# A change to a kernel

A Trainium2 kernel in raw Bass. Each change is traced through the code before it is run; then its result is given, and at the end why.

## The inputs

From the reference program:

~~~python
D_MODEL = 1024
BATCH = 1
SEQ = 2048
DEPTH = 2
CHUNK = 64
N_A_LAYERS = DEPTH // 2
N_B_LAYERS = DEPTH - N_A_LAYERS
RET_HEADS = 4
RET_QK_DIM = D_MODEL // RET_HEADS
RET_V_DIM = 2 * RET_QK_DIM
RET_WIDTH = RET_HEADS * RET_V_DIM
SWA_HEADS = 16
SWA_KV_HEADS = 2
SWA_GROUP = SWA_HEADS // SWA_KV_HEADS
SWA_HEAD_DIM = 64
SWA_WIDTH = SWA_HEADS * SWA_HEAD_DIM
WINDOW = 128
WINDOW_CHUNKS = WINDOW // CHUNK
ROPE_THETA = 10000.0
EPS = 1e-6
NEG_INF = -1e30
kernel_name = "yoco_retention_swa_sink_hybrid"
_drawn_inputs = setup_inputs
def setup_inputs(seed: int = 0) -> dict:
    key = jax.random.key(seed)
    ks = jax.random.split(key, 12)
    f32 = jnp.float32
    x = jax.random.normal(ks[0], (BATCH, SEQ, D_MODEL), f32)
    ret_norm = 1.0 + 0.02 * jax.random.normal(ks[1], (N_A_LAYERS, D_MODEL), f32)
    ret_w_in = jax.random.normal(ks[2], (N_A_LAYERS, D_MODEL, 2 * D_MODEL + 2 * RET_WIDTH), f32) * D_MODEL ** -0.5
    ret_w_out = jax.random.normal(ks[3], (N_A_LAYERS, RET_WIDTH, D_MODEL), f32) * RET_WIDTH ** -0.5
    kv_norm = 1.0 + 0.02 * jax.random.normal(ks[4], (D_MODEL,), f32)
    w_kv = jax.random.normal(ks[5], (D_MODEL, 2 * SWA_KV_HEADS * SWA_HEAD_DIM), f32) * D_MODEL ** -0.5
    swa_norm = 1.0 + 0.02 * jax.random.normal(ks[6], (N_B_LAYERS, D_MODEL), f32)
    swa_w_in = jax.random.normal(ks[7], (N_B_LAYERS, D_MODEL, 2 * SWA_WIDTH), f32) * D_MODEL ** -0.5
    swa_sinks = 2.0 + jax.random.normal(ks[8], (N_B_LAYERS, SWA_HEADS), f32)
    swa_w_out = jax.random.normal(ks[9], (N_B_LAYERS, SWA_WIDTH, D_MODEL), f32) * SWA_WIDTH ** -0.5
    final_norm = 1.0 + 0.02 * jax.random.normal(ks[10], (D_MODEL,), f32)
    return {"x": x, "ret_norm": ret_norm, "ret_w_in": ret_w_in, "ret_w_out": ret_w_out,
            "kv_norm": kv_norm, "w_kv": w_kv, "swa_norm": swa_norm, "swa_w_in": swa_w_in,
            "swa_sinks": swa_sinks, "swa_w_out": swa_w_out, "final_norm": final_norm}
def setup_inputs(seed=0):
    import zlib
    import numpy as np
    out = dict(_drawn_inputs(seed))
    spreads = {}
    factors = {'kv_norm': 8.0, 'swa_norm': 8.0, 'swa_sinks': 8.0, 'final_norm': 2.923}
    for name, (base, spread) in spreads.items():
        noise = np.random.default_rng([zlib.crc32(name.encode()), seed]).standard_normal(out[name].shape)
        drawn = base * np.exp(spread * noise) if base else spread * noise
        out[name] = __import__('jax').numpy.asarray(drawn.astype(out[name].dtype))
    for name, factor in factors.items():
        out[name] = (out[name] * factor).astype(out[name].dtype)
    return out
~~~

## The kernel

This version passes the check below. Parts that the changes do not touch are left out, as marked.

~~~python
from contextlib import ExitStack
import numpy as np
import concourse.bass as bass
from concourse import mybir
F32 = mybir.dt.float32
F32R = mybir.dt.float32r
I32 = mybir.dt.int32
ALU = mybir.AluOpType
ACT = mybir.ActivationFunctionType
AX_X = mybir.AxisListType.X
P = 128
SEQ, D = 2048, 1024
BT = 512
BLOCKS = SEQ // BT
TT = BT // P
KT = D // P
HEADS, DK, DV = 4, 256, 512
RC = 256
SH, SKV, SD = 16, 2, 64
CH = 64
NCH = BT // CH
EPS = 1e-6
X_ORDER = (4, 5, 6, 7, 0, 1, 2, 3)
NEG = -1e30
CHUNK = 2048
HEAD_CHUNKS = 8
POST_CHUNKS = 14
KV, Q0, Q1, O0 = 0, 1, 5, 10
GATE_CHUNK = [3, 3, 4, 4, 7, 7, 8, 9]
HALF_CHUNKS = (8, 9)
STEP_CHUNK = {0: 6, 3: 7, 7: 8, 10: 9, 12: 10, 15: 11}
BLOCK_CHUNKS = HEADS * HEAD_CHUNKS + POST_CHUNKS
class Count:
    def __init__(self, sem, head=0, post=0, unit=1, credit=0):
        self.sem, self.head, self.post = sem, head, post
        self.unit, self.credit = unit, credit
        self.total = HEADS * head + post
class Place:
    def __init__(self, section, b=0, h=None):
        self.section, self.b, self.h = section, b, h
    def __call__(self, c, n):
        if self.section == "start":
            return n * c.unit
        base = c.credit + n
        if self.section == "post":
            base += HEADS * c.head
        assert base > 0
        value = self.b * (c.total * c.unit) + base * c.unit
        if self.section == "head" and c.head:
            value = value + self.h * (c.head * c.unit)
        return value
def build(nc, x, x_t, stream, rope_a, rope_b, mask, ident, ret_cols, gains, sinks, fnorm, out):
    with ExitStack() as ctx:
        def sb(name, shape, dt=F32):
            return ctx.enter_context(nc.sbuf_tensor(name, shape, dt))
        def count(name, **kw):
            return Count(ctx.enter_context(nc.semaphore(name)), **kw)
        ps = ctx.enter_context(nc.psum_tensor("ps", [P, 8, 512], F32))
# ... lines 59 to 62 left out
        split_w = nc.dram_tensor("split_w", [BLOCK_CHUNKS * P, 2, CHUNK], F32, kind="Internal").ap()
# ... lines 64 to 73 left out
        tri = sb("tri", [P, 2 * RC])
# ... lines 75 to 91 left out
        ors = sb("ors", [P, 4])
        oscale = sb("oscale", [P, 4])
        obias = sb("obias", [P, 4])
        mx = sb("mx", [P, 4])
        mxs = sb("mxs", [P, 4])
        nm = sb("nm", [P, 2, 4])
        sd = sb("sd", [P, 2, 4])
        esum = sb("esum", [P, 2, 4])
        esk = sb("esk", [P, 2, 4])
        den = sb("den", [P, 4])
        rinv = sb("rinv", [P, 4])
        junk = sb("junk", [P, 16])
        fr = sb("fr", [P, 12288], F32R)
        qhl = [fr[:, i * 1024:(i + 1) * 1024].rearrange("p (d t) -> p d t", d=2) for i in range(2)]
        khl = [fr[:, 2048 + i * 1024:2048 + (i + 1) * 1024].rearrange("p (d t) -> p d t", d=2) for i in range(2)]
        shl = [fr[:, 2048 + i * 1024:2048 + (i + 1) * 1024].rearrange("p (c k q) -> p c k q", c=2, k=2) for i in range(2)]
        kthl = [fr[:, 4096 + i * 1024:4096 + (i + 1) * 1024].rearrange("p (t d) -> p t d", t=TT) for i in range(2)]
        vhl = [fr[:, 6144 + i * 2048:6144 + (i + 1) * 2048].rearrange("p (t e) -> p t e", t=TT) for i in range(2)]
        ythl = [fr[:, 6144 + i * 2048:6144 + (i + 1) * 2048].rearrange("p (e t) -> p e t", e=4) for i in range(2)]
        rhl = [fr[:, 10240 + i * 1024:10240 + (i + 1) * 1024].rearrange("p (d e) -> p d e", d=2) for i in range(2)]
        y2hl = [fr[:, i * 4096:(i + 1) * 4096].rearrange("p (k t) -> p k t", k=KT) for i in range(2)]
        pthl = [fr[:, 8192 + i * 1024:8192 + (i + 1) * 1024].rearrange("p (a c) -> p a c", a=2) for i in range(2)]
        ff = sb("ff", [P, 10240])
        rot = ff[:, 0:1024].rearrange("p (d t) -> p d t", d=2)
        sinp = ff[:, 1024:2048].rearrange("p (d t) -> p d t", d=2)
        on = ff[:, 0:2048].rearrange("p (t e) -> p t e", t=TT)
        sg = ff[:, 2048:4096].rearrange("p (t e) -> p t e", t=TT)
        krot = ff[:, 4096:5120].rearrange("p (d t) -> p d t", d=2)
        smask = ff[:, 5120:6144].rearrange("p (c k) -> p c k", c=2)
        qt = ff[:, 0:4096].rearrange("p (i n f c) -> p i n f c", i=2, n=NCH, f=4)
        sgt = ff[:, 4096:8192].rearrange("p (f t) -> p f t", f=KT)
        probs = ff[:, 8192:9216].rearrange("p (a j k) -> p a j k", a=2, j=4)
        rrow = cosa[:, 0, :]
        rdiag = ff[:, 8704:9216].rearrange("p (t k) -> p t k", t=TT)
        qrot = ff[:, 9216:9728]
        qsin = ff[:, 9728:10240]
        fn = ff[:, 9216:10240]
        xt = ff[:, 0:4096].rearrange("p (k t) -> p k t", k=KT)
        held = ff[:, 0:2048].rearrange("p (f t) -> p f t", f=4)
        squares = ff[:, 4096:8192].rearrange("p (t d) -> p t d", t=TT)
        xtok = ff[:, 6144:10240].rearrange("p (t d) -> p t d", t=TT)
        consts = count("consts_loaded")
        inits = count("memory_initialised")
        mhalf_set = count("exponent_set")
# ... lines 136 to 163 left out
        rrow_mm = count("inverse_rms_row", post=1)
        rrow_done = count("inverse_rms_row_stored", post=1)
        rope_mul = count("rope_products", head=4)
        rope_rot = count("rope_rotated", head=4)
        q_hi = count("q_hi", head=1)
        q_lo = count("q_lo", head=1)
        k_hi = count("k_hi", head=1)
        k_lo = count("k_lo", head=1)
        v_mm = count("v_tile", head=3)
        v_hi = count("v_hi", head=4)
        v_lo = count("v_lo", head=4)
        kt_mm = count("k_transposed", head=1)
        kt_hi = count("kt_hi", head=1)
        kt_lo = count("kt_lo", head=1)
        s_mm = count("scores", head=2)
        s_masked = count("scores_masked", head=2)
        s_hi = count("s_hi", head=2)
        s_lo = count("s_lo", head=2)
        u_mm = count("state_update", head=2)
        a_new = count("state_new", head=2, credit=1)
        r_hi = count("r_hi", head=2)
        r_lo = count("r_lo", head=2)
        o_cross = count("o_cross_terms", head=1)
        o_mm = count("o_tile", head=4, credit=1)
        o_stat = count("o_stats", head=4)
        o_mv = count("o_mean_var", head=4)
        o_var1 = count("o_var_scaled", head=1)
        o_var = count("o_var", head=1)
        o_rstd = count("o_rstd", head=1)
        o_scale = count("o_scale", head=1)
        o_bias = count("o_bias", head=1)
# ... lines 195 to 244 left out
        INITS, CONSTS = 6, 4
        passed = ctx.enter_context(nc.semaphore("waits_passed"))
        block = ctx.enter_context(nc.Block())
        def chunk_view(c, kt):
            return [w[c % 2].rearrange("p (k n) -> p k n", k=kt) for w in (whi, wlo)]
        def chunk_gain(n):
            c = n - HEADS * HEAD_CHUNKS
            if c < 0 or c >= O0:
                return None
            if c == KV:
                return 1, 0, KT, CHUNK
            if c in (Q0, Q0 + 1, Q1, Q1 + 1):
                return 2, 4 * ((c - Q0) % 2), 4, CHUNK
            return 2, 0, KT, CHUNK // 2 if c in HALF_CHUNKS else CHUNK
# ... lines 259 to 261 left out
            def width(n):
                return CHUNK // 2 if n - HEADS * HEAD_CHUNKS in HALF_CHUNKS else CHUNK
            def raw_source(n):
                post = n - HEADS * HEAD_CHUNKS
                row = n - (post > HALF_CHUNKS[0])
                first = CHUNK // 2 if post == HALF_CHUNKS[1] else 0
                return stream[row * P:(row + 1) * P, first:first + width(n)]
            def store_chunk(n):
                sp.wait_ge(w_ready[n % 2].sem, 16 * (n // 2 + 1))
                sp.dma_start(split_w[n * P:(n + 1) * P, :, 0:width(n)],
                             whl[n % 2][:, :, 0:width(n)].bitcast(F32)).then_inc(w_stored[n % 2].sem, 16)
# ... lines 273 to 284 left out
            def load_split(at, c, src, width):
                sp.wait_ge(w_used.sem, at(w_used, c - 1))
                sp.dma_start(whl[c % 2][:, :, 0:width].bitcast(F32), src).then_inc(w_ready[c % 2].sem, 16)
# ... lines 288 to 306 left out
            def x_root(n):
                cols = slice(4, 16) if n else slice(0, 4)
                pool.wait_ge(xms_done.sem, n + 1)
                pool.tensor_tensor(xall[:, cols], xms[:, cols], mhalf[:, cols], ALU.pow).then_inc(xrstd_done.sem, 1)
            def h_root(at, n):
                pool.wait_ge(ms_done.sem, at(ms_done, n))
                pool.tensor_tensor(rstd[:, :], ms[:, :], mhalf[:, 0:4], ALU.pow).then_inc(rstd_done.sem, 1)
# ... lines 314 to 328 left out
            def o_root(at):
                pool.wait_ge(o_var.sem, at(o_var, 1))
                pool.tensor_tensor(ors[:, :], ov2[:, :], mhalf[:, 0:4], ALU.pow).then_inc(o_rstd.sem, 1)
# ... lines 332 to 359 left out
        def _(pe):
            def three(dst, lhs, rhs, start, stop):
                pe.matmul(dst, lhs[0], rhs[0], start=start, stop=False)
                pe.matmul(dst, lhs[0], rhs[1], start=False, stop=False)
                return pe.matmul(dst, lhs[1], rhs[0], start=False, stop=stop)
            def over_tokens(t, bank, c, width, xs, first_kt, kts, start, stop):
                w = chunk_view(c, kts)
                for k in range(kts):
                    tok = slice(t * P, (t + 1) * P)
                    mm = three(ps[:, bank, 0:width], [v[:, first_kt + k, tok] for v in xs],
                               [v[:, k, 0:width] for v in w], start and k == 0, stop and k == kts - 1)
                return mm
            xs = [xhi, xlo]
            def w_wait(at, c):
                pe.wait_ge(w_ready[c % 2].sem, at(w_ready[c % 2], c // 2 + 1))
            def next_rms_row(at, bank):
                pe.wait_ge(xdiag_done.sem, at(xdiag_done, 1))
                for t in range(TT):
                    mm = pe.matmul(ps[:, bank, t * P:(t + 1) * P], rdiag[:, t, :], idt[:, :], start=True, stop=True)
                mm.then_inc(xrow_mm.sem, 1)
            def one_block(b, first, last):
                def one_head(h, begin=False):
# ... lines 382 to 405 left out
                    mm.then_inc(w_used.sem, 1)
                    pe.wait_ge(rope_rot.sem, at(rope_rot, 4))
                    pe.wait_ge(h_add.sem, at(h_add, 0))
                    pe.wait_ge(h2_add.sem, at(h2_add, 0))
                    for t in range(TT):
                        for d in range(2):
                            n = 2 * t + d
                            tr = pe.transpose(ps[:, 6 + n // 4, (n % 4) * P:(n % 4 + 1) * P],
                                              krot[:, d, t * P:(t + 1) * P], idt[:, :])
                    tr.then_inc(kt_mm.sem, 1)
                    pe.wait_ge(q_lo.sem, at(q_lo, 1))
                    pe.wait_ge(k_lo.sem, at(k_lo, 1))
                    for c in range(2):
                        for k in range(2):
                            for d in range(2):
                                key, qry = slice((2 * c + k) * P, (2 * c + k + 1) * P), slice(c * RC, (c + 1) * RC)
                                mm = three(ps[:, 4 + c, k * RC:(k + 1) * RC], [v[:, d, key] for v in khl],
                                           [v[:, d, qry] for v in qhl], d == 0, d == 1)
                        mm.then_inc(s_mm.sem, 1)
                    w_wait(at, 4 - 1)
                    for t in range(TT):
                        mm = over_tokens(t, t, 3, DV, xs, 4, 4, False, True)
                        mm.then_inc(v_mm.sem if t < 3 else w_used.sem, 1)
                    def update(c, times=1):
                        for d in range(2):
                            for k in range(2):
                                t = 2 * c + k
                                mm = three(ps[:, 2 * c + d, :], [v[:, t, d * P:(d + 1) * P] for v in kthl],
                                           [v[:, t, :] for v in vhl], k == 0, k == 1)
                            if first and c == 0 and d == 0:
                                mm.then_inc(o_cross.sem, 1)
                        mm.then_inc(u_mm.sem, times)
                    def cross(t):
                        for d in range(2):
                            mm = three(ps[:, 4 + t, :], [v[:, d, t * P:(t + 1) * P] for v in qhl],
                                       [v[:, d, :] for v in rhl], d == 0, False)
                        return mm
                    def inner(t, alone=False):
                        c = t // 2
                        for k in range(t % 2 + 1):
                            mm = three(ps[:, 4 + t, :], [v[:, c, k, (t % 2) * P:(t % 2 + 1) * P] for v in shl],
                                       [v[:, 2 * c + k, :] for v in vhl], alone and k == 0, k == t % 2)
                        mm.then_inc(o_mm.sem, 1)
                    pe.wait_ge(kt_lo.sem, at(kt_lo, 1))
                    pe.wait_ge(v_lo.sem, at(v_lo, 2))
                    update(0, 2 if last else 1)
                    pe.wait_ge(r_lo.sem, at(r_lo, 1))
                    pe.wait_ge(s_lo.sem, at(s_lo, 2))
                    if not first:
                        cross(0)
                        cross(1).then_inc(o_cross.sem, 1)
                    inner(0, first)
                    inner(1, first)
                    pe.wait_ge(v_lo.sem, at(v_lo, 4))
                    if not last:
                        update(1)
# ... lines 462 to 465 left out
                    def transpose_y(t):
                        pe.wait_ge(y_done.sem, at(y_done, t + 1))
                        for e in range(4):
                            tr = pe.transpose(ps[:, 4 + t, e * P:(e + 1) * P], on[:, t, e * P:(e + 1) * P], idt[:, :])
                        tr.then_inc(yt_mm.sem, 1)
# ... lines 471 to 515 left out
                def query_tile(i, half, t):
                    mm = over_tokens(t, (4 if i == 0 else 0) + t, Q0 + half, BT, xs, 4 * half, 4, half == 0, half == 1)
                    if half == 1 and t < 3:
                        mm.then_inc(q2_mm.sem, 1)
                    elif t == 3:
                        mm.then_inc(w_used.sem, 1)
                def transpose_q(i, t):
                    pe.wait_ge(q2_rot.sem, at(q2_rot, 2 * (4 * i + t + 1)))
                    for f in range(4):
                        tr = pe.transpose(ps[:, (4 if i == 0 else 0) + t, f * P:(f + 1) * P],
                                          qrot[:, f * P:(f + 1) * P], idt[:, :])
                    tr.then_inc(q2_tr.sem, 1)
# ... lines 528 to 547 left out
                def gate_half(f, half):
                    c = GATE_CHUNK[f]
                    if half == 0 and GATE_CHUNK[f - 1] != c:
                        w_wait(at, c)
                    width = CHUNK // 2 if c in HALF_CHUNKS else CHUNK
                    w = [v[c % 2][:, 0:width].rearrange("p (k n) -> p k n", k=KT) for v in (whi, wlo)]
                    col = 0 if c in HALF_CHUNKS else (f % 2) * P
                    for k in range(4 * half, 4 * half + 4):
                        mm = three(ps[:, f % 4, :], [v[:, k, col:col + P] for v in w],
                                   [v[:, k, :] for v in xs], k == 0, k == KT - 1)
                    if half == 1:
                        mm.then_inc(g2_mm.sem if f in (0, 2, 4) else w_used.sem, 1)
# ... lines 560 to 568 left out
                def scores(s):
                    i, n = divmod(s, NCH)
                    if n == 0:
                        pe.wait_ge(q2_out.sem, at(q2_out, 4 * (i + 1)))
                    if s >= 2:
                        pe.wait_ge(e_done.sem, at(e_done, s - 1))
                    step = 6 if n % 2 else 5
                    for r in range(2):
                        mm = pe.matmul(ps[:, 4 + s % 2, r * 256:(r + 1) * 256],
                                       qt[:, i, n, 2 * r:2 * r + 2, :].rearrange("p f c -> p (f c)"),
                                       kwin[:, :, n // 2:n // 2 + step + 1:step, :], start=True, stop=True)
                    mm.then_inc(qk.sem, 1)
                def transpose_p(s):
                    pe.wait_ge(p_done.sem, at(p_done, s + 1))
                    if s >= 1:
                        pe.wait_ge(pt_lo.sem, at(pt_lo, s))
                    for j in range(4):
                        tr = pe.transpose(ps[:, 6, j * P:(j + 1) * P], probs[:, s % 2, j, :], idt[:, :])
                    tr.then_inc(p_tr.sem, 1)
                def values(s):
                    n = s % NCH
                    pe.wait_ge(pt_lo.sem, at(pt_lo, s + 1))
                    if s >= 1:
                        pe.wait_ge(y2.sem, at(y2, 2 * s))
                    if s == 0:
                        pe.wait_ge(v_win.sem, at(v_win, 2))
                    three(ps[:, 7, :], [vwin[:, w, n % 2, n // 2, :] for w in range(2)],
                          [v[:, s % 2, :] for v in pthl], True, True).then_inc(pv.sem, 1)
                def window_out(n, half, t):
                    w = chunk_view(2 * half + n, 4)
                    for k in range(4):
                        mm = three(ps[:, 4 * n + t, :], [v[:, 4 * half + k, t * P:(t + 1) * P] for v in y2hl],
                                   [v[:, k, :] for v in w], half == 0 and k == 0, half == 1 and k == 3)
                    if t == 3:
                        mm.then_inc(w_used.sem, 1)
                    elif half == 1:
                        mm.then_inc(o2_mm.sem, 1)
# ... lines 606 to 661 left out
        def _(act):
            def square_sums(at, final):
                for t in range(TT):
                    if final:
                        act.wait_ge(h2_add.sem, at(h2_add, 5 + t))
                    act.activation(squares[:, t, :], hres[:, t, :], ACT.Square, accum_out=ssq[:, t:t + 1]).then_inc(sq_sum.sem, 1)
            def load_xt(i, blk):
                act.dma_start(xt[:, 4 * i:4 * i + 4, :],
                              x_t[bass.ds(blk * P, P), i * 4 * BT:(i + 1) * 4 * BT].rearrange("p (k t) -> p k t", k=4)
                              ).then_inc(xt_loaded[i].sem, 16)
            def load_ropes(blk):
                act.dma_start(cosa[:, :, :], rope_a[bass.ds(blk * P, P), :].rearrange("p (a t) -> p a t", a=2)).then_inc(ropes_loaded.sem, 16)
                act.dma_start(cosb[:, :, :], rope_b[bass.ds(blk * P, P), :].rearrange("p (a t) -> p a t", a=2)).then_inc(ropes_loaded.sem, 16)
            def load_x(blk):
                act.dma_start(hres[:, :, :], x[bass.ds(blk * BT, BT), :].rearrange("(t p) d -> p t d", p=P)).then_inc(x_loaded.sem, 16)
            def next_hi(at, half):
                act.wait_ge(xt_loaded[half].sem, at(xt_loaded[half], 1))
                for k in range(4 * half, 4 * half + 4):
                    act.activation(xhi[:, k, :], xt[:, k, :], ACT.Copy, scale=gain[:, 0, k:k + 1]).then_inc(x_hi.sem, 1)
            def load_rows(blk):
                act.dma_start(xtok, x[blk * BT:(blk + 1) * BT, :].rearrange("(t p) d -> p t d", p=P)).then_inc(xtok_loaded.sem, 16)
            def row_squares(blk):
                act.wait_ge(xtok_loaded.sem, 16 * blk)
                for t in range(TT):
                    ins = act.activation(xtok[:, t, :], xtok[:, t, :], ACT.Square, accum_out=xssq[:, 4 * blk + t:4 * blk + t + 1])
                ins.then_inc(xsq_sum.sem, 1)
# ... lines 688 to 700 left out
            def store_out(blk):
                for t in range(TT):
                    act.wait_ge(fin.sem, Place("post", blk)(fin, t + 1))
                    act.dma_start(out[bass.ds(blk * BT + t * P, P), :], hres[:, t, :]).then_inc(out_stored.sem, 16)
            def one_block(b, first, last):
                def one_head(h, seam=False):
# ... lines 707 to 710 left out
                    act.wait_ge(rope_rot.sem, at(rope_rot, 2))
                    act.activation(qhl[0], rot, ACT.Copy).then_inc(q_hi.sem, 1)
                    act.wait_ge(rope_rot.sem, at(rope_rot, 4))
                    act.activation(khl[0], krot, ACT.Copy).then_inc(k_hi.sem, 1)
                    if first and h == 0:
                        act.wait_ge(xrow_mm.sem, 1)
                        load_rows(1)
                    act.wait_ge(a_new.sem, at(a_new, 0))
                    act.sem_inc(passed, 1)
                    act.activation(rhl[0].rearrange("p d e -> p (d e)"), st, ACT.Copy, scale=col(12)).then_inc(r_hi.sem, 1)
                    act.wait_ge(kt_mm.sem, at(kt_mm, 1))
                    act.activation(kthl[0].rearrange("p t d -> p (t d)"), ps[:, 6:8, :].rearrange("p a c -> p (a c)"),
                                   ACT.Copy).then_inc(kt_hi.sem, 1)
                    act.wait_ge(s_mm.sem, at(s_mm, 2))
                    for c in range(2):
                        act.wait_ge(s_masked.sem, at(s_masked, c + 1))
                        act.activation(shl[0][:, c].rearrange("p k q -> p (k q)"), smask[:, c, :], ACT.Copy).then_inc(s_hi.sem, 1)
                    if seam:
                        store_out(b - 1)
                    act.wait_ge(vcol_done.sem, at(vcol_done, 0))
                    for t in range(TT):
                        if t < 3:
                            act.wait_ge(v_mm.sem, at(v_mm, t + 1))
                        else:
                            act.wait_ge(w_used.sem, at(w_used, 4))
                        act.sem_inc(passed, 1)
                        act.activation(vhl[0][:, t, :], ps[:, t, :], ACT.Copy, scale=vcol[:, h, t:t + 1]).then_inc(v_hi.sem, 1)
                    act.wait_ge(a_new.sem, at(a_new, 1))
                    act.wait_ge(o_cross.sem, at(o_cross, 1))
                    act.sem_inc(passed, 1)
                    act.activation(rhl[0].rearrange("p d e -> p (d e)"), st, ACT.Copy, scale=col(12)).then_inc(r_hi.sem, 1)
                    if seam:
                        act.wait_ge(out_stored.sem, Place("post", b - 1)(out_stored, 4))
# ... lines 744 to 749 left out
                    def yt_to_hi(t):
                        act.wait_ge(yt_mm.sem, at(yt_mm, t + 1))
                        act.activation(ythl[0][:, :, t * P:(t + 1) * P], ps[:, 4 + t, :].rearrange("p (e c) -> p e c", e=4),
                                       ACT.Copy).then_inc(yt_hi.sem, 1)
                    act.wait_ge(o_bias.sem, at(o_bias, 1))
                    for t in range(TT):
# ... lines 756 to 774 left out
                for k in range(KT):
                    act.wait_ge(ht_done.sem, at(ht_done, k + 1))
                    act.activation(xhi[:, k, :], ps[:, k, :], ACT.Copy).then_inc(x_hi.sem, 1)
                square_sums(at, False)
                act.activation(kwin[:, :, 5, :], kwin[:, :, 9, :], ACT.Copy).then_inc(k_carry.sem, 1)
                act.wait_ge(k_parts.sem, at(k_parts, 2))
                act.wait_ge(v_carry.sem, at(v_carry, 1))
                for t in range(TT):
                    act.activation(vwin[:, 0, 1, t, :], ps[:, t, P:2 * P], ACT.Copy, scale=rstd[:, t:t + 1]).then_inc(v2_hi.sem, 1)
                act.wait_ge(k_tr.sem, at(k_tr, 1))
                act.wait_ge(k_carry.sem, at(k_carry, 1))
                for g in range(SKV):
                    rows = slice(g * SD, (g + 1) * SD)
                    for odd in range(2):
                        act.activation(kwin[rows, g, 6 * odd:6 * odd + 4, :],
                                       ps[rows, 0, :].rearrange("p (t o c) -> p t o c", t=TT, o=2)[:, :, odd, :],
                                       ACT.Copy).then_inc(k_win.sem, 1)
                act.wait_ge(rrow_mm.sem, at(rrow_mm, 1))
                act.activation(rrow, ps[:, 1, :], ACT.Copy).then_inc(rrow_done.sem, 1)
                def store_q(i, t):
                    act.wait_ge(q2_tr.sem, at(q2_tr, 4 * i + t + 1))
                    act.activation(qt[:, i, 2 * t:2 * t + 2, :, :],
                                   ps[:, (4 if i == 0 else 0) + t, :].rearrange("p (f n c) -> p n f c", f=4, n=2),
                                   ACT.Copy, scale=SD ** -0.5).then_inc(q2_out.sem, 1)
                def gate_silu(f):
                    act.wait_ge(g2_scaled.sem, at(g2_scaled, f + 1))
                    act.activation(sgt[:, f, :], sgt[:, f, :], ACT.Silu).then_inc(g2_silu.sem, 1)
# ... lines 802 to 805 left out
                def split_y(f):
                    act.activation(y2hl[0][:, f, :], sgt[:, f, :], ACT.Copy).then_inc(y2_hi.sem, 1)
                for s in range(18):
                    if s < 16:
# ... lines 810 to 819 left out
                    if s >= 1 and s < 17:
                        act.wait_ge(p_tr.sem, at(p_tr, s))
                        if s >= 3:
                            act.wait_ge(pv.sem, at(pv, s - 2))
                        act.activation(pthl[0][:, (s - 1) % 2, :], ps[:, 6, :], ACT.Copy).then_inc(pt_hi.sem, 1)
                    if s == 16:
                        for f in range(4, 8):
# ... lines 827 to 856 left out
        def _(dve):
            def less_hi(dst, src, hi, c):
                return dve.tensor_tensor(dst, src, hi.bitcast(F32), ALU.subtract).then_inc(c.sem, 1)
            def scaled_less_hi(dst, src, scale, hi, c):
                return dve.scalar_tensor_tensor(dst, src, scale, hi.bitcast(F32), ALU.mult, ALU.subtract).then_inc(c.sem, 1)
            def mean_square(at, n, squares):
                dve.wait_ge(sq_sum.sem, at(sq_sum, squares))
                dve.tensor_scalar(ms[:, :], ssq[:, :], 1.0 / D, EPS, ALU.mult, ALU.add).then_inc(ms_done.sem, 1)
            def spread(root, c):
                dve.tensor_tensor(rdiag, ones[:, :].unsqueeze(1).broadcast_to([P, TT, P]),
                                  root[:, :].unsqueeze(2).broadcast_to([P, TT, P]), ALU.mult).then_inc(c.sem, 1)
            def next_root(at, blk):
                dve.tensor_copy(xrstd[:, :], xall[:, bass.ds(blk * 4, 4)]).then_inc(vcol_step.sem, 1)
                dve.wait_ge(vcol_step.sem, at(vcol_step, 1))
                dve.tensor_tensor(vcol[:, :, :], rcol[:, :].rearrange("p (h c) -> p h c", h=HEADS)[:, :, 0:4],
                                  xrstd[:, :].unsqueeze(1).broadcast_to([P, HEADS, 4]), ALU.mult).then_inc(vcol_done.sem, 1)
                spread(xrstd, xdiag_done)
            def scale_ropes(at, bank):
                dve.wait_ge(ropes_loaded.sem, at(ropes_loaded, 2))
                dve.wait_ge(xrow_mm.sem, at(xrow_mm, 1))
                dve.tensor_tensor(cosa[:, :, :], cosa[:, :, :], ps[:, bank:bank + 1, :].broadcast_to([P, 2, BT]),
                                  ALU.mult).then_inc(ropes_scaled.sem, 1)
            def next_lo(at, first, n):
                k = X_ORDER[n]
                dve.wait_ge(x_hi.sem, at(x_hi, first + n + 1))
                scaled_less_hi(xlo[:, k, :], xt[:, k, :], gain[:, 0, k:k + 1], xhi[:, k, :], x_lo)
            def split_chunk(n):
                dve.wait_ge(w_hi.sem, n + 1)
                if chunk_gain(n) is None:
                    ins = dve.tensor_tensor(wlo[n % 2], raw[n % 2][:, :], whi[n % 2].bitcast(F32), ALU.subtract)
                else:
                    norm, first_kt, kts, width = chunk_gain(n)
                    lo, hi, src = [v[:, 0:width].rearrange("p (k n) -> p k n", k=kts) for v in (wlo[n % 2], whi[n % 2], raw[n % 2])]
                    for k in range(kts):
                        ins = dve.scalar_tensor_tensor(lo[:, k, :], src[:, k, :], gain[:, norm, first_kt + k:first_kt + k + 1],
                                                       hi[:, k, :].bitcast(F32), ALU.mult, ALU.subtract)
                ins.then_inc(w_ready[n % 2].sem, 16)
# ... lines 894 to 899 left out
            dve.wait_ge(xsq_sum.sem, 1)
            dve.tensor_scalar(xms[:, 0:4], xssq[:, 0:4], 1.0 / D, EPS, ALU.mult, ALU.add).then_inc(xms_done.sem, 1)
            split_chunk(1)
            dve.wait_ge(consts.sem, 16 * CONSTS)
# ... lines 904 to 907 left out
            def norm_tile(blk, t, roots):
                dve.wait_ge(rstd_done.sem, Place("post", blk)(rstd_done, roots))
                dve.scalar_tensor_tensor(hres[:, t, :], hres[:, t, :], rstd[:, t:t + 1], fn[:, :],
                                         ALU.mult, ALU.mult).then_inc(fin.sem, 1)
            def final_norm(blk):
                dve.wait_ge(fn_loaded.sem, Place("post", blk)(fn_loaded, 1))
                for t in range(TT):
                    norm_tile(blk, t, 2)
            def one_block(b, first, last):
                def one_head(h, seam=False):
# ... lines 918 to 924 left out
                    def rope(n, dst):
                        both = [P, 2, BT]
                        dve.tensor_tensor(rot, ps[:, 2 * n:2 * n + 2, :], cosa[:, 0:1, :].broadcast_to(both), ALU.mult).then_inc(rope_mul.sem, 1)
                        dve.tensor_tensor(sinp, ps[:, 2 * n:2 * n + 2, :], cosa[:, 1:2, :].broadcast_to(both), ALU.mult).then_inc(rope_mul.sem, 1)
                        dve.wait_ge(rope_mul.sem, at(rope_mul, 2 * n + 2))
                        dve.tensor_tensor(dst[:, 0, :], rot[:, 0, :], sinp[:, 1, :], ALU.subtract).then_inc(rope_rot.sem, 1)
                        dve.tensor_tensor(dst[:, 1, :], rot[:, 1, :], sinp[:, 0, :], ALU.add).then_inc(rope_rot.sem, 1)
# ... lines 932 to 935 left out
                    dve.wait_ge(q_hi.sem, at(q_hi, 1))
                    less_hi(qhl[1], rot, qhl[0], q_lo)
                    if first:
                        split_chunk(n0 + 2)
                    dve.wait_ge(q_lo.sem, at(q_lo, 1))
                    dve.wait_ge(w_used.sem, at(w_used, 2))
                    rope(1, krot)
                    dve.wait_ge(rope_rot.sem, at(rope_rot, 4))
                    dve.wait_ge(k_hi.sem, at(k_hi, 1))
                    less_hi(khl[1], krot, khl[0], k_lo)
                    dve.wait_ge(r_hi.sem, at(r_hi, 1))
                    scaled_less_hi(r_flat[1], st, col(12), r_flat[0], r_lo)
                    if first:
                        split_chunk(n0 + 3)
                    if seam:
                        final_norm(b - 1)
                    dve.wait_ge(kt_hi.sem, at(kt_hi, 1))
                    less_hi(kthl[1].rearrange("p t d -> p (t d)"), ps[:, 6:8, :].rearrange("p a c -> p (a c)"),
                            kthl[0].rearrange("p t d -> p (t d)"), kt_lo)
                    for c in range(2):
                        dve.wait_ge(s_mm.sem, at(s_mm, c + 1))
                        dve.tensor_tensor(smask[:, c, :], ps[:, 4 + c, :], tri[:, :], ALU.mult).then_inc(s_masked.sem, 1)
                    for c in range(2):
                        dve.wait_ge(s_masked.sem, at(s_masked, c + 1))
                        dve.wait_ge(s_hi.sem, at(s_hi, c + 1))
                        less_hi(shl[1][:, c].rearrange("p k q -> p (k q)"), smask[:, c, :],
                                shl[0][:, c].rearrange("p k q -> p (k q)"), s_lo)
                    if first:
                        split_chunk(n0 + 4)
                    for t in range(TT):
                        dve.wait_ge(v_hi.sem, at(v_hi, t + 1))
                        scaled_less_hi(vhl[1][:, t, :], ps[:, t, :], vcol[:, h, t:t + 1], vhl[0][:, t, :], v_lo)
                    def state_update(c, times=1):
                        dve.wait_ge(u_mm.sem, at(u_mm, c + 1))
                        dve.wait_ge(r_lo.sem, at(r_lo, c + 1))
                        dve.scalar_tensor_tensor(st, st, col(12), ps[:, 2 * c:2 * c + 2, :].rearrange("p d e -> p (d e)"),
                                                 ALU.mult, ALU.add).then_inc(a_new.sem, times)
                    def statistics(t):
                        dve.wait_ge(o_mm.sem, at(o_mm, t + 1))
                        dve.bn_stats(bst[:, t, :], ps[:, 4 + t, :]).then_inc(o_stat.sem, 1)
                        dve.wait_ge(o_stat.sem, at(o_stat, t + 1))
                        dve.sem_inc(passed, 1)
                        dve.bn_aggr(mv[:, t, :], bst[:, t, :]).then_inc(o_mv.sem, 1)
# ... lines 979 to 990 left out
                    dve.wait_ge(o_mv.sem, at(o_mv, 4))
                    dve.tensor_tensor(ov[:, :], mv[:, :, 1], col(4, 4), ALU.mult).then_inc(o_var1.sem, 1)
                    dve.wait_ge(o_var1.sem, at(o_var1, 1))
                    dve.tensor_scalar(ov2[:, :], ov[:, :], EPS, None, ALU.add).then_inc(o_var.sem, 1)
                    dve.wait_ge(o_rstd.sem, at(o_rstd, 1))
                    dve.tensor_tensor(oscale[:, :], ors[:, :], col(8, 4), ALU.mult).then_inc(o_scale.sem, 1)
                    dve.wait_ge(o_scale.sem, at(o_scale, 1))
                    dve.scalar_tensor_tensor(obias[:, :], mv[:, :, 0], -1.0, oscale[:, :], ALU.mult, ALU.mult).then_inc(o_bias.sem, 1)
                    def gate_y(t):
                        dve.wait_ge(o_norm.sem, at(o_norm, t + 1))
                        dve.wait_ge(g_silu.sem, at(g_silu, t + 1))
                        dve.tensor_tensor(on[:, t, :], on[:, t, :], sg[:, t, :], ALU.mult).then_inc(y_done.sem, 1)
                    def split_yt(t):
                        dve.wait_ge(yt_hi.sem, at(yt_hi, t + 1))
                        less_hi(ythl[1][:, :, t * P:(t + 1) * P], ps[:, 4 + t, :].rearrange("p (e c) -> p e c", e=4),
                                ythl[0][:, :, t * P:(t + 1) * P], yt_lo)
                    def add_to_h(n, t):
                        if t < 3:
                            dve.wait_ge(out_mm.sem, at(out_mm, 3 * n + t + 1))
                        else:
                            dve.wait_ge(w_used.sem, at(w_used, 7 + n))
                        cols = hres[:, t, n * 512:(n + 1) * 512]
                        dve.tensor_tensor(cols, cols, ps[:, 4 * n + t, :], ALU.add).then_inc(h_add.sem, 1)
                    if first:
                        split_chunk(n0 + 6)
                    if first and h == 3:
                        dve.wait_ge(xsq_sum.sem, 4)
                        dve.tensor_scalar(xms[:, 4:16], xssq[:, 4:16], 1.0 / D, EPS, ALU.mult, ALU.add).then_inc(xms_done.sem, 1)
                    dve.wait_ge(x_loaded.sem, at(x_loaded, 0))
                    gate_y(0)
# ... lines 1021 to 1055 left out
                dve.tensor_tensor(tab, tab, rstd[:, :].unsqueeze(1).unsqueeze(3).broadcast_to([P, 2, TT, 32]),
                                  ALU.mult).then_inc(cosb_scaled.sem, 1)
                spread(rstd, rdiag_done)
                dve.wait_ge(w_used.sem, at(w_used, KV + 1))
                dve.wait_ge(cosb_scaled.sem, at(cosb_scaled, 1))
                for dst, a in ((qrot, 0), (qsin, 1)):
                    dve.tensor_tensor(dst.rearrange("p (t g c) -> p t g c", t=TT, g=4),
                                      ps[:, 0:4, 0:P].rearrange("p t (g c) -> p t g c", g=4),
                                      cosb[:, a, :].rearrange("p (t c) -> p t c", t=TT).unsqueeze(2).broadcast_to([P, TT, 4, 32]),
                                      ALU.mult).then_inc(k_parts.sem, 1)
                dve.wait_ge(k_parts.sem, at(k_parts, 2))
                halves = lambda v, g: v.rearrange("p (g a c) -> p g a c", g=g, a=2)
# ... lines 1068 to 1078 left out
                def rope_q(i, t):
# ... lines 1080 to 1094 left out
                    for dst, a in ((r, 0), (q, 1)):
                        dve.tensor_tensor(dst.rearrange("p (g c) -> p g c", c=32), src,
                                          cosb[:, a, t * 32:(t + 1) * 32].unsqueeze(1).broadcast_to([P, 16, 32]),
                                          ALU.mult).then_inc(q2_parts.sem, 1)
                    dve.wait_ge(q2_parts.sem, at(q2_parts, 2 * m + 2))
                    r, q = halves(r, 8), halves(q, 8)
                    dve.tensor_tensor(r[:, :, 0, :], r[:, :, 0, :], q[:, :, 1, :], ALU.subtract).then_inc(q2_rot.sem, 1)
                    dve.tensor_tensor(r[:, :, 1, :], r[:, :, 1, :], q[:, :, 0, :], ALU.add).then_inc(q2_rot.sem, 1)
                def scale_gate(f):
                    if f in (0, 2, 4):
                        dve.wait_ge(g2_mm.sem, at(g2_mm, f // 2 + 1))
                    else:
                        dve.wait_ge(w_used.sem, at(w_used, GATE_CHUNK[f] + 1))
                    dve.tensor_tensor(sgt[:, f, :], ps[:, f % 4, :], rrow, ALU.mult).then_inc(g2_scaled.sem, 1)
                for t in range(TT):
                    if first and t == 1:
# ... lines 1111 to 1119 left out
                def row_max(s):
# ... lines 1121 to 1133 left out
                    dve.wait_ge(mxs_done.sem, at(mxs_done, s + 1))
                    dve.tensor_scalar(nm[:, s % 2, :], mxs[:, :], -1.0, None, ALU.mult).then_inc(nm_done.sem, 1)
                    dve.tensor_tensor(sd[:, s % 2, :], sink[:, i, :], mxs[:, :], ALU.subtract).then_inc(sd_done.sem, 1)
                def probabilities(s):
                    dve.wait_ge(e_done.sem, at(e_done, s + 1))
                    if s >= 1:
                        dve.wait_ge(p_done.sem, at(p_done, s))
                    dve.tensor_tensor(den[:, :], esum[:, s % 2, :], esk[:, s % 2, :], ALU.add).then_inc(den_done.sem, 1)
                    dve.wait_ge(den_done.sem, at(den_done, s + 1))
                    dve.reciprocal(rinv[:, :], den[:, :]).then_inc(rinv_done.sem, 1)
                    dve.wait_ge(rinv_done.sem, at(rinv_done, s + 1))
                    dve.tensor_tensor(probs[:, s % 2], probs[:, s % 2], rinv[:, :].unsqueeze(2).broadcast_to([P, 4, P]), ALU.mult).then_inc(p_done.sem, 1)
                def split_pt(s):
                    dve.wait_ge(pt_hi.sem, at(pt_hi, s + 1))
                    less_hi(pthl[1][:, s % 2, :], ps[:, 6, :], pthl[0][:, s % 2, :], pt_lo)
                def gate(s):
                    i, n = divmod(s, NCH)
                    dve.wait_ge(pv.sem, at(pv, s + 1))
                    for g in range(SKV):
                        rows = slice(g * SD, (g + 1) * SD)
                        o = ps[rows, 7, :].rearrange("p (r g f c) -> p r g f c", r=2, g=2, f=2)[:, :, g]
                        to = (sgt if i == 0 else held)[rows, 0:4, n * CH:(n + 1) * CH].rearrange("p (r f) c -> p r f c", r=2)
                        if i == 0:
                            dve.tensor_tensor(to, o, to, ALU.mult).then_inc(y2.sem, 1)
                        else:
                            dve.tensor_copy(to, o).then_inc(y2.sem, 1)
                def split_y(f):
                    dve.wait_ge(y2_hi.sem, at(y2_hi, f + 1))
                    less_hi(y2hl[1][:, f, :], sgt[:, f, :], y2hl[0][:, f, :], y2_lo)
# ... lines 1163 to 1187 left out
                for f in range(4, 8):
                    dve.tensor_tensor(sgt[:, f, :], held[:, f - 4, :], sgt[:, f, :], ALU.mult).then_inc(y2_gated.sem, 1)
                for f in range(4, 8):
                    split_y(f)
# ... lines 1192 to 1200 left out
                def add_to_h2(n, t):
                    if t < 3:
                        dve.wait_ge(o2_mm.sem, at(o2_mm, 3 * n + t + 1))
                    else:
                        dve.wait_ge(w_used.sem, at(w_used, O0 + 3 + n))
                    cols = hres[:, t, n * 512:(n + 1) * 512]
                    dve.tensor_tensor(cols, cols, ps[:, 4 * n + t, :], ALU.add).then_inc(h2_add.sem, 1)
# ... lines 1208 to 1216 left out
                else:
                    def mean_square_of(t):
                        dve.wait_ge(sq_sum.sem, at(sq_sum, 5 + t))
                        dve.tensor_scalar(ms[:, t:t + 1], ssq[:, t:t + 1], 1.0 / D, EPS, ALU.mult, ALU.add).then_inc(ms_done.sem, 1)
                    add_to_h2(1, 0)
                    add_to_h2(1, 1)
# ... lines 1223 to 1238 left out
    def rope(dim):
        inv = (1.0 / (np.float32(10000.0) ** (np.arange(0, dim, 2, dtype=np.float32) / np.float32(dim)))).astype(np.float32)
        ang = (np.arange(SEQ, dtype=np.float32)[:, None] * inv[None, :]).astype(np.float32)
        return np.cos(ang), np.sin(ang)
# ... lines 1243 to 1289 left out
def kernel(**inputs):
    import concourse.bacc as bacc
    from concourse.bass_utils import run_bass_kernel_spmd as run
    nc = bacc.Bacc("TRN2", target_bir_lowering=False, num_devices=1, dynamic_dma_scratch_size=1024)
    given = {k: np.asarray(v) for k, v in inputs.items()}
    arrays = {k: np.ascontiguousarray(v) for k, v in lay_out(given).items()}
    arrays.update({k: np.ascontiguousarray(v, dtype=np.float32) for k, v in tables().items()})
    aps = {k: nc.dram_tensor(f"in_{k}", list(v.shape), F32, kind="ExternalInput").ap() for k, v in arrays.items()}
    res = nc.dram_tensor("out_0", [SEQ, D], F32, kind="ExternalOutput").ap()
    build(nc, out=res, **aps)
    r = run(nc, [{f"in_{k}": v for k, v in arrays.items()}], core_ids=[0])
    return r.results[0]["out_0"].reshape(1, SEQ, D)
~~~

## The check

Each version is built for the chip and then run in the instruction-level simulator with its race detector on. The run must end, and the outputs must be finite and agree with the reference within bounds. A version can fail by a data race, a semaphore race, a deadlock, NaN or inf, wrong values, a read of memory that it has not written, or a refusal by the build. The simulator fills memory that was never written with NaN and refuses most reads of bytes that still belong to an earlier tile.

## Change 1, to the kernel above

~~~diff
--- before.py
+++ after.py
@@ -418,8 +418,8 @@
                     for c in range(2):
                         for k in range(2):
                             for d in range(2):
-                                key, qry = slice((2 * c + k) * P, (2 * c + k + 1) * P), slice(c * RC, (c + 1) * RC)
-                                mm = three(ps[:, 4 + c, k * RC:(k + 1) * RC], [v[:, d, key] for v in khl],
+                                key, qry = slice((2 * c + k) * P, (2 * c + k + 1) * P), slice(c * RC + k * P, (c + 1) * RC)
+                                mm = three(ps[:, 4 + c, k * (RC + P):(k + 1) * RC], [v[:, d, key] for v in khl],
                                            [v[:, d, qry] for v in qhl], d == 0, d == 1)
                         mm.then_inc(s_mm.sem, 1)
                     w_wait(at, 4 - 1)
~~~

### Trace

1. The single hunk is in PE `one_head`, in the score loops.
   - `qry` now starts at `c * RC + k * P`; the rhs slices of `qhl` are affected.
   - The destination now starts at column `k * (RC + P)` of bank `4 + c`; banks 4 and 5 are affected.
   - Semaphores, flags, `key` and the readers of banks 4 and 5 are untouched.

2. Shapes, with RC = 256 and P = 128.
   - c=0, k=0: `key` is 0:128, `qry` is 0:256, destination bank 4 columns 0:256.
   - c=0, k=1: `key` is 128:256, `qry` is 128:256, destination columns 384:512, so 128 columns meet 128 queries.
   - c=1, k=0: `key` is 256:384, `qry` is 256:512, bank 5 columns 0:256.
   - c=1, k=1: `key` is 384:512, `qry` is 384:512, bank 5 columns 384:512.

   Every output lies in one bank and matches its rhs width. Operands remain SBUF in, PSUM out. The build has no shape to object to here.

3. Is column placement right? Previously k=1 held queries 0:256 of the chunk at columns 256:512, so queries 128:256 lay at 384:512. They still do. The block no longer computed is key tile 1 against query tile 0, columns 256:384, which causality should mask.

4. Does the second `start=True` spoil the k=0 result? With d=0 the flag is set, and the Trainium skill's PSUM page says `first_mm` clears the bits over the whole 2 KiB bank and leaves the data. The k=0 group has finished its d=1 matmuls before k=1 starts, so nothing adds to columns 0:256 afterwards. Within k=1, d=1 adds to columns 384:512, whose bits d=0 set. Closed by the loop order and by data survival.

5. Who reads columns 256:384? DVE: `dve.tensor_tensor(smask[:, c, :], ps[:, 4 + c, :], tri[:, :], ALU.mult)`. It takes all 512 columns of the bank after `s_mm` reaches c + 1. `tri` is `[P, 2 * RC]`, so the product covers the uncomputed 128 columns too. ACT then copies all of `smask[:, c, :]` into `shl[0][:, c]`, and DVE subtracts over the same extent.

6. Does PE consume that block? `inner(t)` runs `for k in range(t % 2 + 1)`. For t=0 and t=2 only k=0 is used, queries 0:128. For t=1 and t=3, k=1 is read at `(t % 2) * P`, queries 128:256. The block k=1, queries 0:128 never enters a matmul. Finite stale contents would therefore do no harm to values.

7. Are the contents finite in a late trip, block 1, head 2? Banks 4 and 5 then hold earlier results: `inner` and `cross` write all 512 columns of `ps[:, 4 + t, :]`, and `transpose_y` and the output sums follow there. PE waits `h_add` and `h2_add` before the score section. Stale but written data times `tri`; ordering of the old PE writes to the DVE read runs through the in-order matmuls and `s_mm`. That trip closes.

8. First trip, block 0, head 0: what wrote bank 4 and bank 5 columns 256:384 earlier? `rope(0)` reads banks 0 and 1, and `rope(1)` reads banks 2 and 3, so the q and k projections are there. The v tiles are in banks `t`, 0 to 3; the transposes write `6 + n // 4`, banks 6 and 7. The o tiles in banks 4 to 7 come after the scores. `h_add` and `h2_add` at count 0 guard banks last used by the previous output projection, and in the first head no such projection has run.

9. Could the initial row of inverse rms cover them? `next_rms_row(at, bank)` writes 512 columns, but of one bank only; its first call is left out. At most one of banks 4 and 5 could be covered, and the other remains. `memory_initialised` has its instructions left out; no printed line fills PSUM, and the Pool engine cannot reach PSUM. Those left-out lines cannot be settled here.

10. Consequence: the first `smask` product, for c=0 or c=1, reads 128 columns per partition that nothing printed has written. The simulator holds NaN there, and NaN times a zero of `tri` is still NaN in `smask` and `shl`. Zero masking is no protection. The old code wrote all 512 columns before this read.

11. Weighing: no wait or increment count changes, so deadlock and semaphore races have no source. The unused block keeps NaN out of the outputs, so wrong values are not the first event. The certain one on every schedule is the DVE read of never-written PSUM in head 0 of block 0; the NaN in `smask` is its by-product. The forecast is a refused read of unwritten memory, with NaN on the way as the nearest alternative.

Verdict before the run: it reads memory that it has not written, or goes out of bounds (chance of passing: 10 in 100).

### Result

The version read memory that it had not written, or went out of bounds.

~~~text
RuntimeError: Attempt to read data for psum tensor ps (id: 1) accessed memory that's partially uninitialized
~~~

## Trying a fix

Steps 5, 8 and 10 hold: psum tensor `ps` is partially uninitialized at columns 256:384 of banks 4 and 5, inside the 512-column `smask` read. The repair must make the product and both `shl` split passes skip that block; otherwise unwritten `smask` would be read next.

~~~diff
--- before.py
+++ after.py
@@ -725,5 +725,7 @@
                     for c in range(2):
                         act.wait_ge(s_masked.sem, at(s_masked, c + 1))
-                        act.activation(shl[0][:, c].rearrange("p k q -> p (k q)"), smask[:, c, :], ACT.Copy).then_inc(s_hi.sem, 1)
+                        for cols in (slice(0, RC), slice(RC + P, 2 * RC)):
+                            ins = act.activation(shl[0][:, c].rearrange("p k q -> p (k q)")[:, cols], smask[:, c, cols], ACT.Copy)
+                        ins.then_inc(s_hi.sem, 1)
                     if seam:
                         store_out(b - 1)
@@ -955,10 +957,14 @@
                     for c in range(2):
                         dve.wait_ge(s_mm.sem, at(s_mm, c + 1))
-                        dve.tensor_tensor(smask[:, c, :], ps[:, 4 + c, :], tri[:, :], ALU.mult).then_inc(s_masked.sem, 1)
+                        for cols in (slice(0, RC), slice(RC + P, 2 * RC)):
+                            ins = dve.tensor_tensor(smask[:, c, cols], ps[:, 4 + c, cols], tri[:, cols], ALU.mult)
+                        ins.then_inc(s_masked.sem, 1)
                     for c in range(2):
                         dve.wait_ge(s_masked.sem, at(s_masked, c + 1))
                         dve.wait_ge(s_hi.sem, at(s_hi, c + 1))
-                        less_hi(shl[1][:, c].rearrange("p k q -> p (k q)"), smask[:, c, :],
-                                shl[0][:, c].rearrange("p k q -> p (k q)"), s_lo)
+                        for cols in (slice(0, RC), slice(RC + P, 2 * RC)):
+                            hi, lo = [v[:, c].rearrange("p k q -> p (k q)")[:, cols] for v in shl]
+                            ins = dve.tensor_tensor(lo, smask[:, c, cols], hi.bitcast(F32), ALU.subtract)
+                        ins.then_inc(s_lo.sem, 1)
                     if first:
                         split_chunk(n0 + 4)
~~~

The three passes now touch only columns 0:256 and 384:512, all written by PE, and `inner` reads nothing else. Each pair of instructions increments once, on its second, so the counts of `s_masked`, `s_hi` and `s_lo` stay two per head. The new risk is that the first instruction is covered only by in-order completion, a pattern `row_squares` and `split_chunk` already use. A left-out reader of the skipped columns is unlikely. Chance of passing: 90 in 100.

The patched version passed the check.

The pass bears out the cause: with columns 256:384 unread, nothing is refused; it was not run on a chip. The patch cures the fault, keeps the whole change and adds no wait. "The repair must make" overstates: filling the columns before the read would also do. The `shl` hunks were not tested alone, and "unwritten `smask`" and "A left-out reader" guess at left-out lines. The message names neither columns nor banks, so "partially uninitialized at columns 256:384 of banks 4 and 5" says more than it does: the columns come from the diff, and the two runs bear out one bank at least. The printed code shows no other place to mend.

## Why change 1 failed

The rule comes from the check: a DVE `tensor_tensor` read of memory never written, as here, is refused, whether or not a result depends on it.

Before the change the `k=1` matmuls wrote `k * RC:(k + 1) * RC`, columns 256:512, and that protected the full-width read.

On a chip the read returns what PSUM holds; the Trainium skill's PSUM page says zeros in a fresh process, otherwise leftovers. The stale block reaches no result there, so the checker alone objects.

The trace in hindsight. The forecast was right. Step 5 decided it, by setting the full-width DVE read against the narrowed write; steps 8 and 10 placed it in the first head.

Steps 10 and 11 went too far on NaN: the read itself was refused, so the run put no NaN from it into `smask` or `shl`.

Step 9 rested on left-out lines: the bank of the first `next_rms_row` call and the initial fills. Step 8 too saw only part of the PE code before the scores. Step 11's "certain one on every schedule" therefore leaned on them too. The message, with the pass of the patched version, settles that doubt for at least one of the two banks, though not which. No second fault showed.

To carry over. When a write is narrowed, check every reader of the old extent, first of all in the first trip, where no earlier write may cover the rest: multiplying by a mask still reads the unwritten columns.
